# A change to a kernel

A Trainium2 kernel in raw Bass. Each change is traced through the code before it is run; then its result is given, and at the end why.

## The inputs

From the reference program:

~~~python
D_MODEL = 1024
BATCH = 1
SEQ = 256
DEPTH = 2
GRID_W = 64
CTX_LEN = 256
MIX_WIDTH = D_MODEL
A_WIDTH = MIX_WIDTH // 2
B_WIDTH = MIX_WIDTH - A_WIDTH
SHORT_CONV_W = 3
CONFORMER_CONV_W = 31
AB_IN = 3 * A_WIDTH + 2 * B_WIDTH
C_HEAD_DIM = 64
C_V_DIM = 2 * C_HEAD_DIM
C_HEADS = (MIX_WIDTH // 2) // C_V_DIM
C_QK = C_HEADS * 2 * C_HEAD_DIM
C_V = C_HEADS * C_V_DIM
HY_WIDTH = MIX_WIDTH - C_V
CD_IN = 2 * C_QK + C_V + 3 * HY_WIDTH
Q_BLOCK = 128
ROPE_THETA = 10000.0
HY_BANDS = 16
HY_EMB = 2 * HY_BANDS + 1
HY_ORDER = 64
HY_MIN_DECAY = math.log(1e-2) / 1.5
HY_MAX_DECAY = math.log(1e-2) / 0.3
N_EXPERTS = 16
EXPERT_FF = 1024
EC_CAPACITY = 2
NORM_EPS = 1e-6
SUBLN_EPS = 1e-5
NA_HEADS = 8
NA_HEAD_DIM = 64
NA_WIN_ROWS = 8
NA_WIN_COLS = 16
NA_QCOL_BLOCK = NA_WIN_COLS
NA_KCOL_BLOCK = 2 * NA_WIN_COLS
SW_HEADS = 8
SW_KV_HEADS = 2
SW_HEAD_DIM = 64
SW_WINDOW = 128
SW_BLOCK = 128
REL_BUCKETS = 32
REL_MAX_DIST = 128
D_FF = 2816
N_BRANCHES = 2
EPS = 1e-6
NEG = -1e30
def setup_inputs(seed=0):
    out = dict(first_inputs(seed))
    for name, value in second_inputs(seed + 1).items():
        if name != "x":
            out[name + "_2"] = value
    return out
def setup_inputs(seed=0):
    import zlib
    import numpy as np
    out = dict(_drawn_inputs(seed))
    spreads = {}
    factors = {'conv_b_bias': 7.278,
     'ln_b_g': 2.731,
     'ln_b_b': 8.0,
     'g_q': 4.969,
     'g_k': 5.701,
     'lam_q2': 8.0,
     'lam_k2': 6.277,
     'g_subln': 3.351,
     'hf_b1': 3.569,
     'hf_freq': 4.902,
     'hf_b2': 2.731,
     'mix_norm_2': 3.719,
     'b_gate_2': 8.0,
     'na_q_norm_2': 8.0,
     'na_k_norm_2': 8.0,
     'na_rpb_2': 4.141,
     'sw_q_norm_2': 8.0,
     'sw_k_norm_2': 8.0,
     'sw_sink_2': 8.0,
     't5_rel_table_2': 8.0}
    for name, (base, spread) in spreads.items():
        noise = np.random.default_rng([zlib.crc32(name.encode()), seed]).standard_normal(out[name].shape)
        drawn = base * np.exp(spread * noise) if base else spread * noise
        out[name] = jnp.asarray(drawn.astype(out[name].dtype))
    for name, factor in factors.items():
        out[name] = (out[name] * factor).astype(out[name].dtype)
    return out
~~~

## The kernel

This version passes the check below. Parts that the changes do not touch are left out, as marked.

~~~python
import math
import numpy as np
import concourse.bass as bass
from concourse import mybir
F32 = mybir.dt.float32
ACT = mybir.ActivationFunctionType
ALU = mybir.AluOpType
AX = mybir.AxisListType
P = 128
D = 1024
KB = D // P
T = 256
NS = 2
TT = T // P
# ... lines 15 to 17 left out
NE, CAP = 16, 32
EG = 4
# ... lines 20 to 22 left out
GRID = 64
ROWS = T // GRID
NA_H, SW_H, DH = 8, 8, 64
# ... lines 26 to 31 left out
SLOTS, SLOT = 14, 2048
SCRATCH = 512
ARENA = 18432
LAYERS = 2
def columns(*names):
    at, out = 0, {}
# ... lines 38 to 111 left out
def late_constants(table):
# ... lines 113 to 121 left out
    rows = np.concatenate([np.concatenate([hot, window]), np.concatenate([table, np.ones((1, SW_H))])], axis=1)
    return np.concatenate([by_rows(na)[::-1], padded(rows)], axis=1).astype(np.float32)
class Signal:
    def __init__(self, nc, name, known, unit=1):
        self.name, self.unit, self.n = name, unit, 0
        self.sem = nc.alloc_semaphore(name)
        self.known, self.table = known.get(name), {}
    def up(self, key=None, steps=1):
        self.n += steps * self.unit
        if key is not None:
            assert key not in self.table, key
            self.table[key] = self.n
        return self.sem, steps * self.unit
    def at(self, key):
        return self.sem, 1 if self.known is None else self.known[key]
    def now(self):
        return self.sem, self.n
# ... lines 139 to 141 left out
    def wait_ge(self, sem, value):
        if value > self.seen.get(sem.name, 0):
            self.seen[sem.name] = value
            self.eng.wait_ge(sem, value)
class Box:
    pass
def chunk_plan(a):
# ... lines 149 to 154 left out
    def experts(l):
        def rows(e, which):
# ... lines 157 to 177 left out
    for n, (kind, j) in enumerate(AB_STEPS):
        if n >= FIRST_STEPS:
            step(kind, j)
        for l, pair, q in AB_QUARTERS[n] if n >= FIRST_STEPS else []:
# ... lines 182 to 205 left out
    def ffn(l, n):
        gate, up, down = (a[f"ffn{n}_w_{x}_2"][l] for x in ("gate", "up", "down"))
# ... lines 208 to 210 left out
        for c in range(FB // 2):
            rows = down[256 * c:256 * c + 256, :].reshape(4, 2, 32, D)
# ... lines 213 to 233 left out
WEIGHT_SUMS = (4, 5)
# ... lines 235 to 278 left out
def memory(nc):
    M = Box()
# ... lines 281 to 291 left out
        at = top[0]
# ... lines 293 to 302 left out
    M.ring = [hold(f"ring{s}", 2 * SLOT) for s in range(SLOTS // 2)]
    M.H, M.U = hold("hidden", NS, KB, T), hold("normed", NS, KB, T)
    M.vec, M.kept = hold("vectors", NVEC), hold("kept", NKEPT)
    M.lvec = hold("layer_vectors", LAYERS, NLVEC)
    M.sinks = hold("sinks", LAYERS, SW_H)
    modulation = top[0]
    M.MOD = hold("modulation", 2, 6, KB, NS)
    M.FOLD = hold("folded_gains", 2, 2, KB, NS)
    M.small = hold("small", 256)
    M.cond = M.small.rearrange("p (k m) -> p k m", k=KB)
    M.eps = hold("epsilons", 2)
    arena = top[0]
    assert arena + 4 * ARENA <= nc.sbuf_usable_end
    M.banks = [nc.alloc_psum_tensor(f"bank{b}", [P, 512], F32) for b in range(8)]
    end1 = ARENA - NMIDDLE - 2048 - TT * 2 * T
    far = Carve(end1, ARENA)
    M.dft, M.HF = far("dft", TT, 2 * T), far("filter_freq", 4, AW)
    M.rope, M.gains = far("rope", 2, TT * DH), far("rope_gains", 4, DH)
    at = far.at
    M.idft, M.htok = far("idft", 4, T), Carve(at, ARENA)("hf_taps", TT, AW)
    ab = M.ab = Box()
    c = Carve(0, end1)
    M.ada_row, M.ada_turned = c("ada_row", 512), c("ada_turned", 2, 32)
# ... lines 326 to 340 left out
    M.moe = []
    for l in range(2):
        m = Box()
        S = NS - l
# ... lines 345 to 350 left out
        if l == 0:
            first, second, third = Carve(after_ada, low), Carve(low + 2 * SLOT, results), Carve(results, high)
            last = Carve(high + SLOT, end1 - n)
# ... lines 354 to 357 left out
        at = -(-third.at // 8) * 8
# ... lines 359 to 372 left out
    chunk = lambda name, at: put(name, arena + 4 * at, SLOT)
    n = end1 - 4 * SLOT - (2 * KB * NE + 2 * NE + 16)
    M.more_ring = {0: [[chunk("ring_filter_freq", end1 + TT * 2 * T), chunk("ring_pads", -(-low // 8) * 8)],
                       [chunk("ring_z", -(-low // 8) * 8 + SLOT), chunk("ring_filter", -(-high // 8) * 8)]],
                   1: [[put("ring_low", arena + 4 * n, 2 * SLOT)], [put("ring_high", arena + 4 * (n + 2 * SLOT), 2 * SLOT)],
                       [put("ring_far", arena + 4 * end1, 2 * SLOT)],
                       [M.H[:, 1].rearrange("p k t -> p (k t)"), M.U[:, 1].rearrange("p k t -> p (k t)")]]}
# ... lines 380 to 385 left out
    ab.both = [put("ab_sums", arena + 4 * (pads + SLOT + 3 * 4 * P), 2 * T), put("ab_sums_2", arena + 4 * (pads + 2 * SLOT), 2 * T)]
# ... lines 387 to 390 left out
    cd.head_sums, cd.head_roots = c("cd_head_sums", 6, 8), c("cd_head_roots", 6, 8)
    c = Carve(KB * T + 2 * TT * TT * P, end1)
    again = Carve(0, c.at)
    cd.Y, cd.PT = again("cd_y", KB, T), again("cd_probs_t", 2 * TT, TT * P)
    cd.Q, cd.K, cd.V = c("cd_q", HEADS, T), c("cd_k", HEADS, NS * T), c("cd_v", NS * TT, HEADS * P)
# ... lines 396 to 412 left out
    M.squares = {"moe0": ab.sq, "moe1": m.SG.rearrange("p (n t) -> p n t", n=2), "cd": cd.sq}
    cd.last_sq = [M.moe[0].SG, cd.sq[:, 1], cd.sq[:, 0]]
    M.squares_sum = {"moe0": ab.SG, "moe1": m.HT.rearrange("p a b -> p (a b)")[:, 0:T], "cd": cd.rinv}
# ... lines 416 to 423 left out
    gates = y.GATES.rearrange("p n t -> p (n t)")
# ... lines 425 to 433 left out
    y.TW = [M.ring[s].rearrange("p (i k n) -> p i k n", i=4, k=4) for s in WEIGHT_SUMS]
    y.GT = [M.ring[s][:, 0:SLOT].rearrange("p (i k n) -> p i k n", i=4, k=4) for s in WEIGHT_SUMS]
    y.gates_of = [(M.ring[WEIGHT_SUMS[1]][:, SLOT:2 * SLOT] if c < KB // 2 else gates[:, SLOT:2 * SLOT])[:, 512 * (c % 4):512 * (c % 4) + 512]
# ... lines 437 to 440 left out
    y.KS, y.KSX = heads[:, 12 * T:13 * T], heads[:, 13 * T:14 * T]
# ... lines 442 to 444 left out
    spare = M.H[:, 1].rearrange("p k t -> p (k t)")
    y.by_token = [spare[:, 1024 * i:1024 * i + 1024].rearrange("p (t f) -> p t f", t=TT) for i in range(2)]
    y.keys_by_token = y.C1[:, :, 0:P]
# ... lines 448 to 456 stand in the diff
    y.minus_sinks = M.small[:, 224:224 + SW_H]
    y.head_sums, y.head_roots = ([M.small[:, at + 16 * i:at + 16 * i + 16] for i in range(2)] for at in (160, 192))
    return M
# ... lines 460 to 474 left out
CD_GROUPS = (("k", 1), ("q", 0), ("v", 1), ("v", 0))
# ... lines 476 to 484 left out
        at = VEC[name][0] + i
# ... lines 486 to 488 left out
    at, n = KEPT[name]
# ... lines 490 to 492 left out
        at = LVEC[name][0] + i
        return M.lvec[:, l, at:at + 1]
    return lvec
def heads_of_kind(M, what, r):
    y = M.late
    return {"qa": y.QA, "ka": y.KA, "qs": y.QS}[what][:, 2 * r:2 * r + 2, :]
def part_of(y, t, r):
    return ((y.C1[:, 0, :], y.C2[:, 1, :]), (y.C2[:, 0, :], y.C22))[t][r]
# ... lines 501 to 508 stand in the diff
    return x.rearrange("p (n q) -> p n q", q=P)[:, :, ::-1]
def flat(x):
    return x.rearrange("p n t -> p (n t)")
def both(x):
    return x.rearrange("p (s t) -> p s t", s=NS)
def signals(nc, known):
    S = Box()
    S.tensor = Signal(nc, "tensor_done", known)
    S.scalar = Signal(nc, "scalar_done", known)
    S.vector = Signal(nc, "vector_done", known)
    S.pool = Signal(nc, "pool_done", known)
    S.chunk = Signal(nc, "chunk_free", known)
    S.landed = [Signal(nc, f"landed{s}", known, 16) for s in range(SLOTS + 12)]
    S.into = {n: Signal(nc, f"in_{n}", known, 16) for n in
              ("vectors", "kept", "x", "ctx", "filter", "decay", "dft", "middle", "idft", "layers", "late", "sw_bias", "na_bias")}
    S.distance = Signal(nc, "out_distance", known, 16)
    S.spilled = Signal(nc, "hidden_spilled", known, 16)
# ... lines 526 to 531 stand in the diff
    def __init__(self, plan, M, S):
        self.plan, self.S = plan, S
        self.index = {name: i for i, (name, _, _) in enumerate(plan)}
        self.first = {i + c: i for i, n in transfers(plan) for c in range(n)}
# ... lines 536 to 538 left out
        at = lambda *name: self.index[name] // 2
# ... lines 540 to 543 left out
        waiting, self.place, self.before = list(range(own)), {}, {}
        last = {}
        for p in range(-(-len(plan) // 2)):
            for l in range(2):
                if p == come[l]:
                    waiting = more[l] + waiting
                if p >= go[l]:
                    waiting = [x for x in waiting if x not in more[l] + (list(WEIGHT_SUMS) if l else [])]
# ... lines 552 to 561 left out
        at = i % 2
# ... lines 563 to 566 left out
        before = self.before[i // 2]
# ... lines 568 to 579 left out
    def landed(self, name):
        i = self.first[self.index[name]]
        return self.arrival(i).at(i)
    def free(self, name, n=1):
        assert self.S.chunk.n + n == self.index[name] + 1, (name, self.S.chunk.n, self.index[name])
        return self.S.chunk.up(name, n)
# ... lines 586 to 588 left out
def sync_program(nc, a, out, M, S, ring):
    sp = Engine(nc.sync)
    def na_bias(l, q):
        if l:
            sp.wait_ge(*S.vector.at(("biased", l - 1, NA_H // 2 - 1, 1)))
        else:
            sp.wait_ge(*S.vector.at(("moe1", "out", NE // EG - 1, KB - 1, 0)))
        p0 = GRID * (1 - q % 2)
        for kr in range(ROWS):
            to = M.late.NA_BIAS[p0:p0 + GRID, :, q // 2, GRID * kr:GRID * kr + GRID]
            nc.sync.dma_start(to, na_bias_row(a, l, q, kr)).then_inc(*S.into["na_bias"].up((l, q, kr)))
    probs_blocks = [nc.dram_tensor(f"probs_turned{i}", (P * 4 * T,), F32, kind="Internal").ap() for i in range(2)]
    def probs_spilled(l, m):
        sp.wait_ge(*S.vector.at(("turned_2", l, m)))
        if m >= 2:
            sp.wait_ge(*S.probs_in.at((l, m - 2)))
        rows = probs_blocks[m % 2].rearrange("(k b f a n) -> a f (k b) n", k=TT, b=4, f=32, a=4, n=P)
        for q in range(4):
            nc.sync.dma_start(rows[q], M.late.turned[32 * q:32 * q + 32, :].rearrange("p (k n) -> p k n", n=P)).then_inc(
# ... lines 608 to 618 stand in the diff
        name = ring.plan[i][0]
        if i == 2 * ring.come[0]:
            sp.wait_ge(*S.vector.at(("ab", "back", 2 * AB_OUT_GROUPS - 1)))
        if i == 2 * ring.cd_over:
            sp.wait_ge(*S.chunk.at(cd_columns("v")[1]))
            sp.wait_ge(*S.vector.at(("heads", len(HEAD_TILES) - 1)))
        if i == 2 * ring.come[1]:
            sp.wait_ge(*S.vector.at(("hyena_gated", JB - 1)))
# ... lines 627 to 639 stand in the diff
    assert not gate_chunks, gate_chunks
    for p in range(KB // 2):
        half, t = QUARTERS[p]
        sp.wait_ge(*S.vector.at(("hidden", LAYERS - 1, "ffn2", p)))
        rows = out[4 * P * half:4 * P * half + 4 * P, P * t:P * t + P].rearrange("(k p) t -> p k t", p=P)
# ... lines 645 to 651 stand in the diff
    pe = Engine(nc.tensor)
    done, V, A, I = S.tensor, S.vector, S.scalar, S.into
    vec, bank = vec_of(M), M.banks
    ident, ones = (kept_of(M, n) for n in ("ident", "ones"))
    U = M.U
    def mm(o, lhsT, rhs, start, stop):
        return nc.tensor.matmul(o, lhsT, rhs, start=start, stop=stop, skip_group_check=True)
    def turn(o, x):
        return nc.tensor.transpose(o, x, ident[0:x.shape[0], 0:x.shape[0]])
    def ada_columns(c):
# ... lines 662 to 665 left out
        for h in range(2):
            pe.wait_ge(*ring.landed(("ada_columns", h, c)))
# ... lines 668 to 671 left out
        ins.then_inc(*(done.up(("ada_column", c)) if c else ring.free(("ada_columns", 1, 0), 2)))
    def ada_columns_turn(c):
# ... lines 674 to 676 left out
        turn(bank[7][:, P * c:P * c + P], M.ada_row[:, P * c:P * c + P]).then_inc(*done.up(("ada_column_turned", c)))
    def ada_part(l, pair, q, used=None):
# ... lines 679 to 681 left out
        for h in range(2):
            pe.wait_ge(*ring.landed(("ada", l, pair, h, q)))
        for kk in range(2):
            k = 2 * q + kk
            for j in range(4):
                ins = mm(bank[ADA_BANKS[l, pair][0]][32 * j:32 * j + 32, :], M.cond[:, k, :], tiles[j // 2][:, kk, 512 * (j % 2):512 * (j % 2) + 512],
                         k == 0, k == KB - 1)
                if used and (kk, j) == (0, 0):
                    ins.then_inc(*ring.free(*used))
        ins.then_inc(*ring.free(("ada", l, pair, 1, q), 2))
# ... lines 692 to 706 left out
        _, (b, at), row, _ = section_of(M, sec)
# ... lines 708 to 711 left out
    def filter_step(n):
        ab = M.ab
        if n < 2:
            w, x, rows = ((ab.fw1, ab.z, 33), (ab.fw2, ab.hid, 64))[n]
# ... lines 716 to 839 left out
        for half in range(2):
# ... lines 841 to 863 left out
        def product(b, tile, half, ks=range(KB)):
# ... lines 865 to 900 left out
        for n, (kind, j) in enumerate(AB_STEPS):
# ... lines 902 to 938 left out
    def moe(l):
# ... lines 940 to 996 left out
        def into(g, e, which, q):
# ... lines 998 to 1044 left out
        def turned(g, e):
            pe.wait_ge(*V.at((tag, "hidden", g, e)))
            if (l, g, e) == (0, 0, 0):
                pe.wait_ge(*A.at(("ada_turned", 1, 1)))
            if e or g:
                pe.wait_ge(*V.at((tag, "turned") + ((g, e - 1) if e else (g - 1, EG - 1))))
            for c in range(4):
                ins = turn(bank[TURN][:, P * c:P * c + P], m.SG[:, P * c:P * c + P])
            ins.then_inc(*done.up((tag, "turned", g, e)))
        last = NE // EG - 1
# ... lines 1055 to 1112 left out
    def mixer_cd():
# ... lines 1114 to 1130 left out
        def group(c, after_x=None, after_z=None, after_w=None):
# ... lines 1132 to 1135 left out
            last = c + 1 == len(CD_GROUPS) or CD_GROUPS[c + 1][0] != what
# ... lines 1137 to 1201 left out
        def scores(h):
            pe.wait_ge(*A.at(("heads_turned", 5)))
            for b in range(4):
                pe.wait_ge(*(A.at(("exp", h - 1, b)) if h else V.at(("cd", "sums", len(CD_GROUPS) - 1))))
                p0 = 64 * (b % 2)
                mm(bank[b][:, :], cd.Q[p0:p0 + 64, h, P * (b // 2):P * (b // 2) + P], cd.K[p0:p0 + 64, h, :], True, True).then_inc(*done.up(("scores", h, b)))
        def turned(h, qt):
            pe.wait_ge(*V.at(("probs", h, qt)))
            if qt or h:
                pe.wait_ge(*A.at(("turned", h, 0) if qt else ("turned", h - 1, 1)))
            else:
                pe.wait_ge(*V.at(("cd", "sums", len(CD_GROUPS) - 2)))
            for kb in range(4):
                ins = turn(bank[4][:, P * kb:P * kb + P], cd.E[h % 2][:, 2 * qt, P * kb:P * kb + P])
            ins.then_inc(*done.up(("turned", h, qt)))
        def values(h):
            pe.wait_ge(*V.at(("attended", h - 1) if h else ("cd", "sums", len(CD_GROUPS) - 1)))
            pe.wait_ge(*A.at(("turned", h, 1)))
            for kb in range(4):
                ins = mm(bank[5][:, 0:T], cd.V[:, kb, P * h:P * h + P], cd.PT[:, kb, :], kb == 0, kb == 3)
            ins.then_inc(*done.up(("values", h)))
# ... lines 1223 to 1292 left out
    def layer(l, rest):
        y = M.late
        def wait_gained(name, half, tokens, k=3):
# ... lines 1296 to 1383 left out
        def ffn(n, squares, between=None):
# ... lines 1385 to 1417 left out
            last = groups - 2
# ... lines 1419 to 1447 left out
    def mixer_2(l, group, rest):
# ... lines 1449 to 1463 left out
        def keys_turned():
            pe.wait_ge(*V.at(("head_normed", l, "ks")))
            pe.wait_ge(*A.at(("head", l, "qs", 1)))
            for t in range(TT):
                ins = turn(bank[TURN_BANK][:, P * t:P * t + P], y.keys_by_token[:, t, :])
            ins.then_inc(*done.up(("head_turned", l, "ks")))
# ... lines 1470 to 1473 left out
        pe.wait_ge(*ring.landed(name))
# ... lines 1475 to 1478 left out
        ins.then_inc(*ring.free(name))
# ... lines 1480 to 1485 left out
        def gates_first(c):
            name = ("in_2", l, 9 + c)
            tile, (b, d) = ring.tile(name), (bank[x] for x in VALUES_BANK)
            pe.wait_ge(*ring.landed(name))
# ... lines 1490 to 1493 left out
        def gates_rest(c):
# ... lines 1495 to 1501 left out
            gate_product(d[:, 2 * P:3 * P], y.GT[c % 2][:, 3], gate_tokens(1, 1)).then_inc(*ring.free(("in_2", l, 9 + c)))
        def heads_of(m):
            kind, blk = divmod(m, NA_H // 2)
# ... lines 1505 to 1511 stand in the diff
                    q = (y.QS if kind else y.QA)[p0:p0 + DH, blk, P * t:P * t + P]
                    if kind:
                        k = (y.KS if (h // 4) == h % 2 else y.KSX)[p0:p0 + DH, :]
                    else:
# ... lines 1516 to 1542 stand in the diff
            pe.wait_ge(*ring.landed(name))
# ... lines 1544 to 1557 stand in the diff
            if m >= LAG:
                values(m - LAG)
            gates_first(m)
# ... lines 1561 to 1577 stand in the diff
            if c == 0:
                pe.wait_ge(*V.at(("gated", l, KB // 2 - 2, 0)))
            for half in range(2):
# ... lines 1581 to 1584 left out
            ins.then_inc(*ring.free(name))
# ... lines 1586 to 1590 left out
    for l in range(LAYERS):
        rest = layer(l, rest)
    rest()
def scalar_program(nc, a, M, S, ring):
    act = Engine(nc.scalar)
    done, V, TE, I = S.scalar, S.vector, S.tensor, S.into
    vec, bank = vec_of(M), M.banks
# ... lines 1598 to 1609 left out
    def ada_row(l, pair):
        act.wait_ge(*S.chunk.at(("ada", l, pair, 1, KB // 2 - 1)))
        nc.scalar.copy(M.ada_row, bank[ADA_BANKS[l, pair][0]][:, :]).then_inc(*done.up(("ada_row", l, pair)))
    def ada_turned(l, pair):
# ... lines 1614 to 1616 left out
        nc.scalar.copy(turned_of(M, l, pair), bank[ADA_BANKS[l, pair][1]][:, :].rearrange("p (c j m) -> p c j m", c=4, j=4)[:, :, :, 0:NS]).then_inc(*done.up(("ada_turned", l, pair)))
    def section_row(sec):
        act.wait_ge(*S.chunk.at(("ada_section", 1, sec, KB // 2 - 1)))
        b, _, row, _ = section_of(M, sec)
        nc.scalar.copy(row, bank[b][:, 0:2 * P]).then_inc(*done.up(("section_row", sec)))
    def section_turned(sec):
        act.wait_ge(*TE.at(("section_turn", sec)))
        _, (b, at), _, turned = section_of(M, sec)
# ... lines 1625 to 1653 left out
        turned = M.ada_turned[:, 0, :].rearrange("p (c j s) -> p c j s", c=KB // 2, j=4)
# ... lines 1655 to 1676 left out
        for n, (kind, j) in enumerate(AB_STEPS):
# ... lines 1678 to 1710 left out
        before = k - 3 if own else k - 2
# ... lines 1712 to 1794 left out
    def mixer_cd():
# ... lines 1796 to 1857 left out
        def turned(h, qt):
            act.wait_ge(*TE.at(("turned", h, qt)))
            if h == 0:
                act.wait_ge(*V.at(("heads", 5)))
            nc.scalar.copy(cd.PT[:, :, P * qt:P * qt + P], bank[4][:, :].rearrange("p (k q) -> p k q", k=4)).then_inc(*done.up(("turned", h, qt)))
        def values(h):
            act.wait_ge(*TE.at(("values", h)))
            nc.scalar.activation(cd.Y[:, h, :], bank[5][:, 0:T], ACT.Square).then_inc(*done.up(("sub_square", h)))
# ... lines 1866 to 1899 left out
    def layer(l):
# ... lines 1901 to 1910 left out
        def ffn(n):
# ... lines 1912 to 1916 left out
            def bring_back(c):
# ... lines 1918 to 1920 left out
                rows = turned_blocks[c % 2].rearrange("(q p m i) -> p m q i", q=4, p=P, i=32)
                to = flat(y.HID[:, 2 * c:2 * c + 2, :]).rearrange("p (m q i) -> p m q i", q=4, i=32)
                nc.scalar.dma_start(to, rows).then_inc(*S.hidden.up((tag, l, c)))
            for c in range(groups):
# ... lines 1925 to 1936 left out
                if (l, n, c) == (0, 1, 5):
                    act.wait_ge(*S.distance.at("all"))
                    for t in range(TT):
                        pairs = bass.AP(tensor=distances.tensor, offset=P - P * t, ap=[[1, P], [2 * T, SW_H], [1, T]])
# ... lines 1941 to 1967 left out
        def head_root(what, c, n):
# ... lines 1969 to 1981 left out
        for c, (what, *_) in enumerate(MIX_GROUPS):
# ... lines 1983 to 1993 left out
            if what == "va":
# ... lines 1995 to 1997 left out
                for t in range(TT):
                    for rr in range(2):
                        nc.scalar.activation(y.VA[:, t, T * rr:T * rr + T], part_of(y, t, rr), ACT.Identity,
                                             scale=y.rinv_t[:, t:t + 1]).then_inc(*done.up(("va", l) if (t, rr) == (1, 1) else None))
# ... lines 2002 to 2012 left out
            if c == 0:
                act.wait_ge(*V.at(("mix", l, "inverse")))
                nc.scalar.activation(y.rinv_8, y.rinv_t, ACT.Square, scale=DH ** -0.5).then_inc(*done.up())
            head_root(what, c, 8)
        act.wait_ge(*S.chunk.at(("in_2", l, 8)))
        act.wait_ge(*done.at(("va", l)))
# ... lines 2019 to 2021 left out
        def keys_out():
            act.wait_ge(*TE.at(("head_turned", l, "ks")))
            nc.scalar.activation(y.KS, bank[TURN_BANK][:, 0:T], ACT.Identity, scale=gain["ks"]).then_inc(*done.up(("head", l, "ks")))
        lvec = layer_vec_of(M, l)
        def gate_first(c):
            act.wait_ge(*TE.at(("gate_u2", l, c)))
            nc.scalar.copy(y.gates_of[c][:, 3 * P:4 * P], bank[VALUES_BANK[0]][:, 0:P]).then_inc(*done.up(("gate_first", l, c)))
        def gates(c):
            act.wait_ge(*V.at(("gate", l, c)))
            for half in range(2):
                part = y.gates_of[c][:, T * half:T * half + T]
                nc.scalar.activation(part, part, ACT.Sigmoid, bias=lvec("b_gate", 2 * c + half)).then_inc(*done.up(("gate", l, c) if half else None))
        def softmax(m):
            kind, blk = divmod(m, NA_H // 2)
            st = y.stats[:, 64 * (m % 2):64 * (m % 2) + 64]
            for i in range(2):
                act.wait_ge(*V.at(("biased", l, m, i)))
                if kind:
                    h = 2 * blk + i
                    nc.scalar.activation(st[:, 8 + 2 * i:10 + 2 * i], st[:, 2 * i:2 * i + 2], ACT.Exp,
                                         bias=M.sinks[:, l, h:h + 1]).then_inc(*done.up())
                for t in range(TT):
# ... lines 2044 to 2054 stand in the diff
        for m in range(NA_H):
            softmax(m)
            if m >= LAG:
                values(m - LAG)
            gate_first(m)
            if m:
# ... lines 2061 to 2069 stand in the diff
        ffn(2)
    def load_late():
        y = M.late
        act.wait_ge(*S.chunk.at(("expert", 1, NE - 1, 2, KB // 2 - 1)))
        load("late", flat(y.NA_MASK), a["late"][:, 0:TT * T])
        load("late", y.rels, a["late"][:, TT * T:], "all")
    distances = nc.dram_tensor("distance_bias", (SW_H, 2 * T), F32, kind="Internal").ap()
    turned_blocks = [nc.dram_tensor(f"hidden_turned{i}", (P * 2 * T,), F32, kind="Internal").ap() for i in range(2)]
# ... lines 2078 to 2082 left out
    for l in range(LAYERS):
        layer(l)
def vector_program(nc, M, S, ring):
    dve = Engine(nc.vector)
    done, A, TE, I = S.vector, S.scalar, S.tensor, S.into
    v = nc.vector
    vec, bank = vec_of(M), M.banks
# ... lines 2090 to 2095 left out
    def invert(key, x, name=None):
        dve.wait_ge(*A.at(key))
        v.reciprocal(x, x).then_inc(*done.up(name))
        dve.wait_ge(*done.now())
    def ada(l, pair):
        turned = turned_of(M, l, pair)
# ... lines 2102 to 2108 left out
        turned = section_of(M, sec)[3].rearrange("p (c j s) -> p j c s", c=2, j=4)
# ... lines 2110 to 2211 left out
        for half in range(2):
# ... lines 2213 to 2217 left out
    def mixer_ab():
# ... lines 2219 to 2235 left out
        turned = M.ada_turned[:, 0, :].rearrange("p (c h k s) -> p c h k s", c=KB // 2, h=2, k=2)
        bias = vec("b_ada", 0, 2 * KB).rearrange("p (h k o) -> p h k o", h=2, o=1)
        for c in range(KB // 2):
            ks = slice(2 * c, 2 * c + 2)
# ... lines 2240 to 2281 left out
        for n, (kind, j) in enumerate(AB_STEPS):
# ... lines 2283 to 2318 left out
    def router_weights(l):
        m = M.moe[l]
        w = vec("w_router", l * KB * NE, KB * NE).rearrange("p (k e) -> p k e", e=NE)
        rows = kept_of(M, "ident").rearrange("p (g e) -> p g e", g=4)[:, :, 0:NE]
# ... lines 2323 to 2329 left out
        for s in m.streams:
            for n, x in enumerate((M.FOLD[:, l, 1, :, s], M.MOD[:, l, 3, :, s])):
                x = x.rearrange("p (k o) -> p k o", o=1).broadcast_to([P, KB, NE])
                last = (s, n) == (m.streams[-1], 1)
                v.tensor_tensor(m.WR[:, s, :, n, :], w, x, ALU.mult).then_inc(*done.up((f"moe{l}", "weights") if last else None))
    def moe(l):
# ... lines 2336 to 2393 left out
        def hot_weighted(g):
            for i in range(S_):
                for t in range(TT):
# ... lines 2397 to 2400 left out
                    last = (i, t) == (S_ - 1, TT - 1)
# ... lines 2402 to 2436 left out
                v.tensor_tensor(m.SG, bank[1][:, :], m.SG, ALU.mult).then_inc(*done.up((tag, "hidden", g, e)))
                dve.wait_ge(*TE.at((tag, "turned", g, e)))
                if g == NE // EG - 1:
                    v.tensor_copy(m.last_HT[e], bank[3][:, :].rearrange("p (k j) -> p k j", k=KB)).then_inc(*done.up((tag, "turned", g, e)))
                else:
                    v.tensor_copy(m.HT.rearrange("p a b -> p (a b)"), bank[3][:, :]).then_inc(*done.up((tag, "turned", g, e)))
# ... lines 2443 to 2461 left out
    def mixer_cd():
# ... lines 2463 to 2507 left out
        def last_sums(c):
# ... lines 2509 to 2511 left out
            last = c + 1 == len(CD_GROUPS) or CD_GROUPS[c + 1][0] != what
# ... lines 2513 to 2533 left out
        for what, at, scale in (("q", 0, DH ** -0.5), ("k", 2, 1.0)):
# ... lines 2535 to 2549 left out
        def heads(i):
# ... lines 2551 to 2563 left out
            halves = lambda z: z.rearrange("p (h a f) -> p h a f", a=2, f=DH // 2)
# ... lines 2565 to 2680 left out
        at = LVEC[name + "_norm"][0]
# ... lines 2682 to 2684 left out
        at = LVEC[name + "_norm"][0] + 4 * half
# ... lines 2686 to 2696 left out
    def layer(l):
# ... lines 2698 to 2751 left out
        def ffn(n):
            tag = f"ffn{n}"
            groups = GROUPS[tag]
            def hidden(c):
# ... lines 2756 to 2870 left out
        v.tensor_scalar(y.g8[l][:, 0:1], lvec("na_q_norm"), DH ** -0.5, None, ALU.mult).then_inc(*done.up())
        v.tensor_scalar(y.g8[l][:, 1:2], lvec("sw_q_norm"), DH ** -0.5, None, ALU.mult).then_inc(*done.up())
# ... lines 2873 to 2891 left out
        invert(("mix", l, "root_t"), y.rinv_t, ("mix", l, "inverse"))
        last_sums("mix", 0)
        weights_summed("mix", 1, (2, 3))
        for c in range(1, GROUPS["mix"]):
# ... lines 2896 to 2899 left out
            else:
                invert(("mix", l, "root"), y.rinv)
            first_sums("mix", c)
            more_sums("mix", c)
            if more:
                weights_summed("mix", c + 1, (2, 3))
            last_sums("mix", c)
        def keys_scaled():
            inv = y.head_roots[1][:, 0:4].rearrange("p (t h o) -> p t h o", t=TT, o=1)
            for t in range(TT):
                v.tensor_scalar(y.VS[:, t, :], bank[KEYS_BANK][:, T * t + P:T * t + T], y.rinv_t[:, t:t + 1], None,
                                ALU.mult).then_inc(*done.up(("vs", l) if t else None))
            dve.wait_ge(*A.at(("va", l)))
            invert(("head_root", l, "ks"), y.head_roots[1][:, 0:4])
            for t in range(TT):
                by_head = lambda x: x.rearrange("p (h f) -> p h f", f=DH)
# ... lines 2916 to 2925 stand in the diff
            dve.wait_ge(*TE.at(("scores_2", l, m)))
            dve.wait_ge(*(I["sw_bias"].at(TT - 1) if kind else S.pool.at(("na_bias", l, TT - 1))))
            for i in range(2):
                h, top = 2 * blk + i, st[:, 2 * i:2 * i + 2]
                for t in range(TT):
                    v.tensor_tensor_reduce(out=probs_of(y, m, i, t), in0=by_pieces(bank[i][:, T * t:T * t + T]),
                                           in1=by_pieces((y.SW_BIAS if kind else y.NA_BIAS)[:, h, t, :]),
                                           scale=-1.0, scalar=y.minus_sinks[:, h:h + 1] if kind else -3.0 * NEG, op0=ALU.add, op1=ALU.min,
                                           accum_out=top[:, t:t + 1]).then_inc(*done.up(("biased", l, m, i) if t else None))
        def probs(m):
            kind = m // (NA_H // 2)
            st = y.stats[:, 64 * (m % 2):64 * (m % 2) + 64]
            for i in range(2):
# ... lines 2939 to 2945 left out
                for t in range(TT):
                    part = probs_of(y, m, i, t)
                    v.tensor_scalar(part, part, total[:, t:t + 1], None, ALU.mult).then_inc(*done.up(("probs_2", l, m, i) if t else None))
        def turned(m):
            dve.wait_ge(*done.at(("probs_2", l, m, 1)))
            if m:
                dve.wait_ge(*S.probs_out.at((l, m - 1)))
            v.transpose(y.turned, y.SC).then_inc(*done.up(("turned_2", l, m)))
# ... lines 2954 to 2960 left out
        def gates_summed(c):
            b, d, to = gate_parts(c)
            dve.wait_ge(*S.chunk.at(("in_2", l, 9 + c)))
# ... lines 2964 to 2975 left out
        dve.wait_ge(*S.chunk.at(("in_2", l, 8)))
        for m in range(NA_H):
            if m:
                gates_summed(m - 1)
# ... lines 2980 to 2993 stand in the diff
        for p in range(KB // 2):
            for n in range(2):
                b = 2 * (p % 2) + n
                dve.wait_ge(*(S.chunk.at(("branch", l, "sw", 1)) if (p, n) == (KB // 2 - 1, 1) else TE.at(("branch", l, p, n))))
                dve.wait_ge(*done.now())
                g = y.gates_of[KB // 2 * n + p]
                v.tensor_tensor(flat(y.t1[n]), bank[b][:, :], g, ALU.mult).then_inc(*done.up(("gated", l, p, n)))
            dve.wait_ge(*done.now())
            v.tensor_tensor(flat(y.merged[:, 2 * p:2 * p + 2, :]), flat(y.t1[0]), flat(y.t1[1]), ALU.add).then_inc(*done.up(("merged", l, p)))
        for c in range(KB // 2):
            dve.wait_ge(*S.chunk.at(("out_2", l, c)))
            both_blocks = flat(h0[:, 2 * c:2 * c + 2, :])
            v.tensor_tensor(both_blocks, both_blocks, bank[c % 4][:, :], ALU.add).then_inc(*done.up(("hidden", l, "mix", c)))
# ... lines 3007 to 3014 left out
def pool_program(nc, a, M, S, ring):
    pool = Engine(nc.gpsimd)
    done, V, A, TE, I = S.pool, S.vector, S.scalar, S.tensor, S.into
# ... lines 3018 to 3026 left out
    def weights_summed(l, tag):
        names = columns_of(l, tag, 0)
        gate, up, tw = ring.tile(names[0]), ring.tile(names[1]), y.TW[0]
        if tag == "ffn2":
            pool.wait_ge(*TE.at(("values_2", l, NA_H - 1)))
# ... lines 3032 to 3034 left out
        for name in names:
            pool.wait_ge(*ring.landed(name))
# ... lines 3037 to 3041 left out
    def gate_weights_summed(l):
        for c in range(KB):
# ... lines 3044 to 3046 left out
            pool.wait_ge(*ring.landed(name))
            gt = y.GT[c % 2]
            pool.wait_ge(*S.chunk.at(("in_2", l, 7 + c) if c >= 2 else columns_of(l, "mix", GROUPS["mix"] - 2 + c)[1]))
# ... lines 3050 to 3068 left out
    for l in range(LAYERS):
# ... lines 3070 to 3072 left out
        pool.wait_ge(*I["late"].at("all"))
        pool.wait_ge(*S.chunk.at(("down", l, 1, MASKS_AFTER)))
        for t in range(TT):
            for h in range(0, NA_H, 2):
                mask = y.NA_MASK[:, t, :].rearrange("p (o k) -> p o k", o=1).broadcast_to([P, 2, T])
                part = y.NA_BIAS[:, h:h + 2, t, :]
                nc.gpsimd.tensor_tensor(part, part, mask, ALU.add).then_inc(*done.up(("na_bias", l, t) if h == NA_H - 2 else None))
# ... lines 3080 to 3082 left out
def program(nc, a, out, plan, known):
    M, S = memory(nc), signals(nc, known)
    ring = Ring(plan, M, S)
    sync_program(nc, a, out, M, S, ring)
    tensor_program(nc, M, S, ring)
# ... lines 3088 to 3094 stand in the diff
    given = {n: np.asarray(v) for n, v in inputs.items()}
    out = {n: np.ascontiguousarray(given[n]) for n in _SMALL}
    plan = chunk_plan(given)
# ... lines 3098 to 3102 left out
    out["kept"], out["early"], out["middle"], out["late"] = (kept_constants(), early_constants(), middle_constants(given["g_q"][0], given["g_k"][0]),
                                                            late_constants(given["t5_rel_table_2"]))
    return out, plan
def kernel(**inputs):
# ... lines 3107 to 3115 left out
    _, known = build({})
# ... lines 3117 to 3119 left out
~~~

## The check

Each version is built for the chip and then run in the instruction-level simulator with its race detector on. The run must end, and the outputs must be finite and agree with the reference within bounds. A version can fail by a data race, a semaphore race, a deadlock, NaN or inf, wrong values, a read of memory that it has not written, or a refusal by the build. The simulator fills memory that was never written with NaN and refuses most reads of bytes that still belong to an earlier tile.

## Change 1, to the kernel above

~~~diff
--- before.py
+++ after.py
@@ -448,9 +448,9 @@
     y.sq8, y.sq8_heads = M.H[:, 1], heads[:, 0:KB * T].rearrange("p (n t) -> p n t", t=T)
     y.hid, y.hid_turned = spare[:, 0:512], ctx_u[:, 0:512]
     y.SC, y.turned = spare[:, 0:1024], spare[:, 1024:2048]
-    y.pairs = [M.ring[WEIGHT_SUMS[0]][:, SLOT + 1024 * n:SLOT + 1024 * n + 1024] for n in range(2)]
+    y.pairs = [M.ring[WEIGHT_SUMS[0]][:, SLOT + 1024 * n:SLOT + 1024 * n + 1024] for n in range(2)] * (NA_H // 2)
+    y.pairs[NA_H - 1] = y.SC
     y.PT = [x.rearrange("p (k a i t q) -> p i k t a q", k=TT, a=4, i=2, t=TT) for x in y.pairs]
-    y.last_PT = y.pairs[(NA_H - 1) % 2].rearrange("p (k i q) -> p i k q", k=TT, i=2)
     y.t1 = [y.KA[:, 2 * n:2 * n + 2, :] for n in range(2)]
     y.g8, y.stats = [M.small[:, 2 * l:2 * l + 2] for l in range(LAYERS)], M.small[:, 16:16 + 16 * 8]
     y.rinv_t, y.rinv_8 = M.small[:, 144:144 + TT], M.small[:, 146:146 + TT]
@@ -501,8 +501,7 @@
 def wide(x, n):
     return x.rearrange("p (o t) -> p o t", o=1).broadcast_to([P, n, x.shape[1]])
 def probs_of(y, m, i, t):
-    order = "i t k f" if m == NA_H - 1 else "k i t f"
-    return y.SC.rearrange(f"p ({order}) -> p i t k f", i=2, t=TT, f=32)[:, i, t]
+    return y.SC.rearrange("p (k i t f) -> p i t k f", i=2, t=TT, f=32)[:, i, t]
 def by_pieces(x):
     return x.rearrange("p (k f) -> p k f", f=32)
 def reversed_queries(x):
@@ -526,6 +525,7 @@
     S.hidden = Signal(nc, "in_hidden", known, 16)
     S.probs_out = Signal(nc, "out_probs", known, 16)
     S.probs_in = Signal(nc, "in_probs", known, 16)
+    S.keys_in = Signal(nc, "in_keys_swapped", known, 16)
     S.sent = Signal(nc, "out_sent", known, 16)
     return S
 class Ring:
@@ -608,11 +608,15 @@
                 *S.probs_out.up((l, m) if q == 3 else None))
     def probs_brought(l, m):
         sp.wait_ge(*S.probs_out.at((l, m)))
-        if m >= 2:
+        if 2 <= m < NA_H - 1:
             sp.wait_ge(*S.tensor.at(("values_2", l, m - 2)))
         rows = probs_blocks[m % 2].rearrange("(k p n) -> p k n", k=TT, p=P)
-        nc.sync.dma_start(M.late.pairs[m % 2].rearrange("p (k n) -> p k n", k=TT), rows).then_inc(*S.probs_in.up((l, m)))
-    gate_chunks = {ring.index["in_2", l, 9 + m] + 1: (l, m) for l in range(LAYERS) for m in range(NA_H - 1)}
+        nc.sync.dma_start(M.late.pairs[m].rearrange("p (k n) -> p k n", k=TT), rows).then_inc(*S.probs_in.up((l, m)))
+    def keys_swapped(l):
+        sp.wait_ge(*S.scalar.at(("head", l, "ks")))
+        nc.sync.dma_start(M.late.KSX[0:DH, :], M.late.KS[DH:P, :]).then_inc(*S.keys_in.up())
+        nc.sync.dma_start(M.late.KSX[DH:P, :], M.late.KS[0:DH, :]).then_inc(*S.keys_in.up(l))
+    gate_chunks = {ring.index["in_2", l, 9 + m] + 1: (l, m) for l in range(LAYERS) for m in range(NA_H)}
     nc.sync.dma_start(M.H[:, 0], a["x_t"].rearrange("p (k t) -> p k t", k=KB)).then_inc(*S.into["x"].up("all"))
     nc.sync.dma_start(M.H[:, 1], a["ctx_t"].rearrange("p (k t) -> p k t", k=KB)).then_inc(*S.into["ctx"].up("all"))
     for i, n in transfers(ring.plan):
@@ -627,13 +631,17 @@
         pair = gate_chunks.pop(ring.to_be_free(i, n), None)
         if pair:
             probs_spilled(*pair)
+        if pair and pair[1] == NA_H - 1:
+            probs_brought(*pair)
         if ring.to_be_free(i, n):
             sp.wait_ge(S.chunk.sem, ring.to_be_free(i, n))
         for piece, (to, chunks) in enumerate(ring.slots(i, n)):
             last = piece == len(ring.slots(i, n)) - 1
             src = a["stream"][i * P * SLOT:(i + n) * P * SLOT].rearrange("(p n) -> p n", p=P)[:, SLOT * piece:SLOT * (piece + chunks)]
             nc.sync.dma_start(to, src).then_inc(*ring.arrival(i).up(i if last else None))
-        if pair:
+        if pair and pair[1] == 1:
+            keys_swapped(pair[0])
+        if pair and pair[1] < NA_H - 1:
             probs_brought(*pair)
         if name[0] == "gate" and name[2] == 1 and 6 <= name[3] < 6 + ROWS:
             na_bias(name[1], name[3] - 6)
@@ -645,7 +653,7 @@
         nc.sync.dma_start(rows, M.late.h0[:, 4 * half:4 * half + 4, P * t:P * t + P]).then_inc(*S.sent.up("out" if p == KB // 2 - 1 else None))
     sp.wait_ge(*S.sent.at("out"))
 VALUES_BANK = (4, 5)
-VALUES_AT = (6,) * (NA_H - 1) + (7,)
+VALUES_AT = (6, 7) * (NA_H // 2)
 LAG = 3
 KEYS_BANK = 6
 def tensor_program(nc, M, S, ring):
@@ -1505,7 +1513,7 @@
             return kind, blk, [(h, DH * (h % 2)) for h in (2 * blk, 2 * blk + 1)]
         def scores(m):
             kind, blk, heads = heads_of(m)
-            pe.wait_ge(*(V.at(("ks_swapped", l)) if kind else A.at(("head", l, "ka", 1))))
+            pe.wait_ge(*(S.keys_in.at(l) if kind else A.at(("head", l, "ka", 1))))
             pe.wait_ge(*V.at(("biased", l, m - 1, 1) if m else ("mix", l, "z", 2)))
             for t in range(TT):
                 for b, (h, p0) in enumerate(heads):
@@ -1516,27 +1524,20 @@
                         k = y.KA[p0:p0 + DH, blk, :]
                     ins = mm(bank[b][:, T * t:T * t + T], q, k, True, True)
             ins.then_inc(*done.up(("scores_2", l, m)))
-        def turned(m):
-            for i in range(2):
-                pe.wait_ge(*V.at(("probs_2", l, m, i)))
-                for k in range(TT):
-                    for t in range(TT):
-                        ins = turn(bank[2 + i][:, T * k + P * t:T * k + P * t + P], flat(probs_of(y, m, i, t)[:, 4 * k:4 * k + 4]))
-                ins.then_inc(*done.up(("turned_2", l, m, i)))
         def values(m):
             kind, blk, heads = heads_of(m)
-            pe.wait_ge(*A.at(("out_2", l, m - 1) if m else ("va", l)))
+            pe.wait_ge(*A.at(("out_2", l, m - 2) if m >= 2 else ("head", l, "ks") if m else ("va", l)))
             if m == 0:
                 pe.wait_ge(*V.at(("head_normed", l, "ks")))
             if kind:
                 pe.wait_ge(*V.at(("vs", l)))
-            pe.wait_ge(*(A.at(("turned_2", l, m, 1)) if m == NA_H - 1 else S.probs_in.at((l, m))))
+            pe.wait_ge(*S.probs_in.at((l, m)))
             for k in range(TT):
                 for i, (h, p0) in enumerate(heads):
                     v = y.VS[:, k, DH * (h // 4):DH * (h // 4) + DH] if kind else y.VA[:, k, DH * h:DH * h + DH]
-                    ins = mm(bank[VALUES_AT[m]][p0:p0 + DH, 0:T], v, y.last_PT[:, i, k, :] if m == NA_H - 1 else y.PT[m % 2][:, i, k], k == 0, k == TT - 1)
+                    ins = mm(bank[VALUES_AT[m]][p0:p0 + DH, 0:T], v, y.PT[m][:, i, k], k == 0, k == TT - 1)
             ins.then_inc(*done.up(("values_2", l, m)))
-        def branch(p, n):
+        def branch(p, n, halves=(0, 1)):
             c, off = divmod(p, 2)
             b = 2 * (p % 2) + n
             name = ("branch", l, ("na", "sw")[n], c)
@@ -1544,14 +1545,13 @@
             pe.wait_ge(*A.at(("out_2", l, NA_H // 2 * (n + 1) - 1)))
             if p >= 2:
                 pe.wait_ge(*V.at(("gated", l, p - 2, n)))
-            elif p:
-                pe.wait_ge(*A.at(("turned_2", l, NA_H - 1, n)))
-            for half in range(2):
+            for half in halves:
                 for k in range(4):
                     ins = mm(bank[b][:, T * half:T * half + T], ring.tile(name)[:, k, 256 * off + P * half:256 * off + P * half + P],
                              y.OUT2[:, 4 * n + k, :], k == 0, k == 3)
             last = (p, n) == (KB // 2 - 1, 1)
-            ins.then_inc(*(ring.free(name, 4) if last else done.up(("branch", l, p, n))))
+            if halves[-1]:
+                ins.then_inc(*(ring.free(name, 4) if last else done.up(("branch", l, p, n))))
         pairs = NA_H
         for m in range(pairs):
             scores(m)
@@ -1561,17 +1561,17 @@
             gates_rest(m)
             if m == 1:
                 keys_turned()
-        turned(pairs - 1)
-        values(pairs - 3)
         branch(0, 0)
         branch(1, 0)
+        branch(2, 0, (0,))
+        values(pairs - 3)
         values(pairs - 2)
         values(pairs - 1)
-        branch(0, 1)
-        branch(1, 1)
-        for p in range(2, KB // 2):
-            for n in range(2):
-                branch(p, n)
+        branch(2, 0, (1,))
+        for p in range(KB // 2):
+            if p > 2:
+                branch(p, 0)
+            branch(p, 1)
         for c in range(KB // 2):
             name, b = ("out_2", l, c), c % 4
             pe.wait_ge(*ring.landed(name))
@@ -2044,11 +2044,6 @@
                     n = 2 * i + t
                     nc.scalar.activation(probs_of(y, m, i, t), probs_of(y, m, i, t), ACT.Exp, bias=st[:, n:n + 1], scale=-1.0,
                                          accum_out=st[:, 4 + n:5 + n]).then_inc(*done.up(("exp_2", l, m, i, t)))
-        def turned(m):
-            for i in range(2):
-                act.wait_ge(*TE.at(("turned_2", l, m, i)))
-                act.wait_ge(*TE.at(("values_2", l, m - 2)))
-                nc.scalar.copy(y.last_PT[:, i], bank[2 + i][:, :].rearrange("p (k q) -> p k q", k=TT)).then_inc(*done.up(("turned_2", l, m, i)))
         def values(m):
             act.wait_ge(*TE.at(("values_2", l, m)))
             nc.scalar.copy(reversed_queries(y.OUT2[:, m, :]), bank[VALUES_AT[m]][:, 0:T].rearrange("p (n q) -> p n q", q=P)).then_inc(*done.up(("out_2", l, m)))
@@ -2061,9 +2056,8 @@
                 gates(m - 1)
             if m == 1:
                 keys_out()
+        gates(NA_H - 1)
         values(NA_H - 3)
-        turned(NA_H - 1)
-        gates(NA_H - 1)
         values(NA_H - 2)
         values(NA_H - 1)
         squares("ffn2", y.sq8_heads, lambda p: V.at(("hidden", l, "mix", p)))
@@ -2916,10 +2910,6 @@
                 v.scalar_tensor_tensor(out=by_head(y.keys_by_token[:, t, :]), in0=by_head(bank[KEYS_BANK][:, T * t:T * t + P]),
                                        scalar=y.rinv_t[:, t:t + 1], in1=inv[:, t].broadcast_to([P, 2, DH]), op0=ALU.mult,
                                        op1=ALU.mult).then_inc(*done.up(("head_normed", l, "ks") if t else None))
-        def keys_swapped():
-            dve.wait_ge(*A.at(("head", l, "ks")))
-            v.tensor_copy(y.KSX[0:DH, :], y.KS[DH:P, :]).then_inc(*done.up())
-            v.tensor_copy(y.KSX[DH:P, :], y.KS[0:DH, :]).then_inc(*done.up(("ks_swapped", l)))
         def biased(m):
             kind, blk = divmod(m, NA_H // 2)
             st = y.stats[:, 64 * (m % 2):64 * (m % 2) + 64]
@@ -2980,14 +2970,11 @@
             biased(m)
             if m:
                 gates_scaled(m - 1)
+            else:
+                keys_scaled()
             probs(m)
-            if m < NA_H - 1:
-                turned(m)
+            turned(m)
             gates_first(m)
-            if m == 0:
-                keys_scaled()
-            if m == 2:
-                keys_swapped()
         gates_summed(NA_H - 1)
         gates_scaled(NA_H - 1)
         dve.wait_ge(*A.at(("gate", l, KB - 1)))
@@ -3088,7 +3075,7 @@
     scalar_program(nc, a, M, S, ring)
     vector_program(nc, M, S, ring)
     pool_program(nc, a, M, S, ring)
-    every = [S.tensor, S.scalar, S.vector, S.pool, S.chunk, S.distance, S.spilled, S.hidden, S.probs_out, S.probs_in, S.sent, *S.landed, *S.into.values()]
+    every = [S.tensor, S.scalar, S.vector, S.pool, S.chunk, S.distance, S.spilled, S.hidden, S.probs_out, S.probs_in, S.keys_in, S.sent, *S.landed, *S.into.values()]
     return {x.name: x.table for x in every}
 _SMALL = ["hf_w1", "hf_w2", "hf_w3", "sw_sink_2", "na_rpb_2"]
 def lay_out(inputs):
~~~

### Trace

1. Hunks in order.
- `memory`: `y.pairs` becomes eight entries alternating two pieces of `M.ring[4]`; entry 7 becomes `y.SC`. `last_PT` goes and `y.PT` has eight views.
- `probs_of`: one layout for every m.
- `signals`: new `S.keys_in`, unit 16.
- `sync_program`: `probs_brought` waits on values only for 2..6. `keys_swapped` becomes two DMAs. `gate_chunks` covers m = 7, whose spill and bring both precede its chunk.
- `VALUES_AT`: banks 6 and 7 alternate.
- Tensor: `scores` waits on `keys_in`; `turned` is gone; `values` waits on `out_2` of m - 2 and `probs_in`; `branch` takes `halves`; the tail is reordered.
- Scalar: `turned` is gone and `gates(7)` precedes `values(5)`.
- Vector: `keys_swapped` is gone, `keys_scaled` comes before `probs(0)`, `turned(7)` is added.
- `every` gains `keys_in`.

2. Shapes. `[...] * (NA_H // 2)` is 2 × 4 = 8 entries and `pairs[7] = y.SC` is 1024 wide like the others. `"p (k a i t q) -> p i k t a q"` with k=2, a=4, i=2, t=2 leaves q=32, so `y.PT[7][:, i, k]` is [P, 2, 4, 32], 256 columns, as for m = 0..6. `probs_of` with "k i t f" was the layout of m < 7, and m = 7 now takes the same spill. The query order also matches, since `values` on ScalarE applies `reversed_queries` to every m.

3. Can the DMA into `y.SC` meet readers or writers of SC? `probs_brought(l, 7)` waits `probs_out.at((l, 7))`, whose spill waited `turned_2` of 7, the last VectorE read of SC. `probs(7)` and ScalarE's `exp_2` precede that. PE reads it after `probs_in.at((l, 7))`. The next SC writer is VectorE's `merged`; `y.hid` (`spare[:, 0:512]`) in ffn2 and the next layer write it later. `merged` follows `branch(0, 1)`, which waits `out_2` of 7, and the others follow hidden mix, hence merged. Closed.

4. `y.turned` and the DRAM blocks. `turned(7)` waits `probs_out.at((l, 6))`, and spill 7 waits `probs_in.at((l, 5))` before rewriting block 1. Layer 1's `turned(0)` has no wait on `probs_out` of (0, 7), but bring 7 waited for it, `values(7)` waited for the bring, and VectorE reached layer 1 through that. The order is transitive.

5. `pairs` halves. Bring 2 into half 0 waits `values_2` of 0; bring 6 waits `values_2` of 4, and bring 5 waits for 3. Bring 7 needs none. Pool's `weights_summed("ffn2")`, which takes `y.TW[0]`, waits `values_2` of `NA_H - 1`, which follows all others in PE order.

6. Sync queue cycles. At the pair for m = 1 the queue waits `turned_2` of 1, then chunk ("in_2", 10), then `keys_swapped` waits `("head", l, "ks")`. That needs ScalarE's `keys_out` after `gates(0)`, and PE's `keys_turned` after `gates_rest(1)`; neither needs bring 1, since `values(0)` comes at m = 3. VectorE's `turned(2)` needs `probs_out` of 1, already issued. For m = 7: spill waits `turned_2` 7 and `probs_in` 5, bring waits the spill, and only then comes the chunk wait. Bring 6 waits `values(4)`, which PE runs in trip m = 7. No cycle.

7. Does `gate_chunks` find its m = 7 key? `assert not gate_chunks` demands that some transfer has `to_be_free` equal to the index of ("in_2", l, 16) + 1. The `Ring` lines are left out, so this cannot be checked. Seven consecutive single chunks hit in the passing version, which makes an eighth plausible.

8. `keys_in`. Two DMAs of 16 each per layer; `at(0)` is 32, `at(1)` is 64. The Trainium skill's DMA page says only the full count means all data landed, and warns of sharing a semaphore at intermediate values; 32 is the full total of both, and layer 1's pair starts only after layer 0 has consumed its wait. Each DMA moves [64, 256] with dim 0 as partitions. KSX of layer 1 is overwritten after `("head", 1, "ks")`, long after layer 0's scores. Both are issued on the SP queue, with no cast.

9. `keys_scaled` before `probs(0)`: does ScalarE supply `head_root` for "ks" early enough? ScalarE's loop body is printed whole (softmax, values, gate_first, gates, keys_out) and holds no such call, so it precedes `softmax(0)` in ScalarE's stream. `va` is waited on there too. Bank 6 is ready because VectorE waited chunk ("in_2", 8). No cycle.

10. Banks 6 and 7. `values(0)` waits `va` and `head_normed` (the latter reads bank 6); `values(1)` waits `("head", l, "ks")`, ScalarE's read of the turn bank, whose number is left out. From m = 2, `out_2` of m - 2 is the last reader of that bank. ScalarE issues those copies in order.

11. Partial branch. `branch(2, 0, (0,))` uses bank 0 and waits `gated` (l, 0, 0). VectorE gets there after `gates_summed(7)`, `gates_scaled(7)` and `A gate` 7; ScalarE now runs `gates(7)` before `values(5)`, which would otherwise wait on PE held at that branch. So the ScalarE move is what prevents a cycle. `gated(0, 0)` needs only `branch(0, 0)`. Half 1 later starts in the same bank after half 0 has completed; by the PSUM page `start` clears bits, not data. Only `halves[-1]` = 1 signals, so key ("branch", l, 2, 0) is raised once. Remaining order: (0,1), (1,1), (2,1), (3,0), (3,1), with the last freeing 4 chunks.

12. The removed `turned(7)` held PE on `probs_2` 7. Is bank 0 still guarded when `branch(0, 0)` writes it while `biased(7)` may be reading? Its printed waits are the landed chunk and `out_2` of 3; for p = 0 there is none on `biased`. The printed PE work between is `values(4)` (`out_2` 2, `probs_in` 4), `gates_first(7)` and `gates_rest(7)`. The waits of the last two are left out. ScalarE's `gate_first(7)` reads bank 4 after `softmax(7)`, which waits `("biased", l, 7, 1)`. VectorE's `gates_first(7)` also follows `biased(7)`. If `gates_rest` waits on either, bank 0 is covered. The unseen lines decide; nothing printed shows a collision.

13. `branch(1, 0)` on bank 2: its former guard was for the ScalarE copy of `turned`, now gone. Bank 2's mix-group readers precede `("biased", l, 6, 1)`, which `scores(7)` waits for, by VectorE order as far as printed. Bank 1 for `branch(0, 1)` follows `out_2` 7. `gated(0, 0)` writes `y.t1[0]`, which is `KA`, after scores m < 4 are done.

14. Weighing. The new buffer, the semaphore and the reorderings close. Two points rest on unseen lines: the chunk key for m = 7 (a build assertion) and the bank 0 guard (a race). The riskiest access is `branch(0, 0)` into bank 0; it most likely closes through `gates_rest(7)` behind `gate_first(7)` and `softmax(7)`'s wait on `biased`. The forecast is a pass, with a data race as the main alternative.

Verdict before the run: it passes the check (chance of passing: 69 in 100).

### Result

The version failed with a data race.

~~~text
PsumBankConflict: PSUM bank conflict (core 0): DVE READ(bank6) and the earlier Activation READ(bank6) both use PSUM bank 6, partitions 0-31, and nothing orders them: the earlier instruction is Activation instruction #523 and engine DVE is only synchronized with Activation instructions through #514.
Prior Instruction I-10151 : ACT Activation out=[dt.float32@gates_174_set+2368:[[4096, 128], [1, 64]], dt.float32@small_64_set+179:[[256, 128], [1, 1]]] in=[dt.float32@bank6_set+320:[[512, 128], [1, 64]], 0, 1, 0] func=ActivationFunctionType.Square  update:S[scalar_done]++1
Current Instruction I-13213 : DVE TensorScalarPtr out=[dt.float32@ffn_hidden_175_set+4608:[[5632, 128], [1, 128]]] in=[dt.float32@bank6_set+128:[[512, 128], [1, 128]], dt.float32@small_64_set+144:[[256, 128], [1, 1]]] op0=AluOpType.mult reverse0=False op1=AluOpType.bypass reverse1=False apply_transpose=False is_tensor_scalar_addr=False is_scalar_tensor_tensor=False is_tensor_tensor_scan=False negate_second_output=False  update:S[vector_done]++1
~~~

## Trying a fix

The earlier access is ScalarE's `Square` #523 on bank 6, columns 320 to 383, into `small` 179: 192 - 16 + 3, the last of the four key sums at `head_sums[1]`. The current one is VectorE's first multiply in `keys_scaled`, columns 128 to 255 into `VS`, scaled by `rinv_t`. VectorE knows ScalarE only through #514. `keys_scaled` formerly followed `probs(0)`, whose wait on ScalarE's exponentials covered the squares. Moving it ahead of `probs(0)` removed that cover, and its own waits on `va` and `head_root` come after the `VS` loop. A repair has to order the `VS` reads after the squares. Waiting on `("head_root", l, "ks")` first does so and keeps the earlier call; the `va` wait likely precedes the squares and would not suffice.

~~~diff
--- before.py
+++ after.py
@@ -2900,4 +2900,5 @@
             last_sums("mix", c)
         def keys_scaled():
+            dve.wait_ge(*A.at(("head_root", l, "ks")))
             inv = y.head_roots[1][:, 0:4].rearrange("p (t h o) -> p t h o", t=TT, o=1)
             for t in range(TT):
~~~

The root consumes all four key sums, so its completion puts every ScalarE read of bank 6 before VectorE's two `VS` reads. The key is already used by `invert`, and ScalarE reaches the root before `softmax(0)`, so no cycle arises. The wait changes no count or space. What remains is a fault that this one hid: the left-out waits of `gates_rest(7)` must guard bank 0 for `branch(0, 0)`, and the m = 7 chunk key has evidently passed the build. A pass is likely. Chance of passing: 82 in 100.

The patched version failed with a data race.

~~~text
PsumBankConflict: PSUM bank conflict (core 0): PE WRITE(bank0) and the earlier DVE READ(bank0) both use PSUM bank 0, partitions 0-31, and nothing orders them: the earlier instruction is DVE instruction #1367 and engine PE is only synchronized with DVE instructions through #1364. Two engines may not access one 2048-byte PSUM bank within the same 32-partition quadrant at the same time, reads included and whether or not their bytes overlap (here partitions 0-127 on DVE and 0-127 on PE): the bank is one single-ported RAM per partition and the hardware does not arbitrate. On trn2 the NEFF runs to completion and NRT reports TRAINIUM_NC_ERROR_TYPE_PSUM_COLLISION (NRT_EXEC_COMPLETED_WITH_ERR, code 1004), a colliding read can return corrupted data and a colliding Activation or DVE write is mostly dropped; measured for every pairing of a PE write, an Activation read or write and a DVE read or write in one block, clean across quadrants and across banks. Order the two with a semaphore wait, or put them on different banks. (neuron-cc's scheduler fences such pairs, in a pass concourse does not run
~~~

### A second try, on top of the first

The first fault is gone; the one it hid is step 12's open point. VectorE's #1367 reads bank 0, PE writes it, and PE knows VectorE only through #1364; the message is cut before the instructions are printed. The likely pair is `biased(7)`, whose i = 0 passes read `bank[0]` after `scores(7)`, and `branch(0, 0)`, whose b is 0. Every later bank 0 write in `branch` waits on `gated`. The change removed PE's `turned(7)`, whose wait on `probs_2` of 7 had covered that read, and the left-out waits of `gates_rest(7)` evidently do not. `branch(0, 0)` has to wait for `("biased", l, 7, 0)`. Placed in `branch` with n as the index, the wait also names bank 1's reader for `branch(0, 1)`, already covered by `out_2` of 7.

~~~diff
--- before.py
+++ after.py
@@ -1546,4 +1546,6 @@
             if p >= 2:
                 pe.wait_ge(*V.at(("gated", l, p - 2, n)))
+            elif p == 0:
+                pe.wait_ge(*V.at(("biased", l, NA_H - 1, n)))
             for half in halves:
                 for k in range(4):
~~~

The key marks the second of the two bank 0 reads in `biased(7)`, so PE writes after both. `biased(7)` needs only `scores(7)` and earlier work, all issued on PE before `branch(0, 0)`, so no cycle forms. Banks 2 and 3 lost their `turned` traffic and, before `branch(1, 0)` and `branch(1, 1)`, have only mix-group readers in the mixer, as far as printed. The remaining risk is another order that `turned(7)` supplied silently, or a cut message that meant another pair. A pass is more likely than not. Chance of passing: 82 in 100.

The patched version passed the check.

The check passes with both waits. The run after the first try shows that the key wait alone was not enough. No run tested the bank 0 wait alone, and the patched version was not run on a chip. The patch supplies both orders and keeps the moved call. PE gives up starting `branch(0, 0)` before `biased(7)` has read bank 0. The same wait for n = 1 adds no order. That `probs(0)` waits on the exponentials rests on left-out lines, and so does the claim that ScalarE takes all four key sums before the root. The cut message does not print #1367; that it is a read of `biased(7)` was inferred, and the pass with only that wait added bears it out.

## Why change 1 failed

Two engines' accesses to one PSUM bank and quadrant need an order even when both only read. The message and the Trainium skill's PSUM page say so; there a ScalarE read against a VectorE read collides and mostly returns wrong data. On a chip the kernel would meet this whenever the two overlap. Before the change, `probs(0)` very likely ordered the key reads.

The same rule holds for a write: it must be ordered after another engine's earlier reads of that bank and quadrant, directly or through other waits, whichever bytes either touches. Before the change, PE's `turned(7)` supplied that for bank 0 through its wait on `probs_2`.

The trace in hindsight. Step 9 visited the moved call but tested only for a cycle and for bank 6 being written. "Bank 6 is ready because VectorE waited chunk ("in_2", 8)" covers TensorE's writes; it assumed no other reader. "`va` is waited on there too" is true of the function but not of its first read: `dve.wait_ge(*A.at(("va", l)))` stands below the `y.VS` loop.

The printed code would have pointed to it. `invert(("head_root", l, "ks"), ...)` says ScalarE produces a root for the "ks" heads, and `bank[KEYS_BANK]` is where those keys lie, so ScalarE very likely reads bank 6 for the sums, in lines left out. Step 10 does not name those reads either, but its order for `values(0)` holds: `head_normed` comes after the wait on the root. Step 14's statement that the reorderings close was therefore false.

Step 12 asked the right question about bank 0 and named the missing wait on `biased`, then leaned on the left-out waits of `gates_rest(7)`. The run after the first try found a bank 0 read by VectorE that PE's write did not wait for, and the patched version passes with the wait on `biased`. Step 14 named that access as the riskiest but judged that it "most likely closes"; it did not.

To carry over. When a block is moved earlier on one engine, or a block that waited is removed, list each PSUM bank that the moved code, or the code after the removed block, touches. Check that the waits before its first access order it, directly or through other engines, after every other engine's earlier accesses to the same bank and quadrants, reads included. A wait further down the block cannot do that, and a wait for the bank's writer does not by itself cover its readers.
